# A change to a kernel

A Trainium2 kernel in raw Bass. Each change is traced through the code before it is run; then its result is given, and at the end why.

## The inputs

From the reference program:

~~~python
D_MODEL = 1024
BATCH = 1
SEQ = 256
DEPTH = 1
HEAD_DIM = 64
SWA_Q_HEADS = 8
SWA_KV_HEADS = 2
SWA_GROUP = SWA_Q_HEADS // SWA_KV_HEADS
WINDOW = 128
FOX_HEADS = 4
MLA_HEADS = 4
MLA_Q_RANK = 256
MLA_KV_RANK = 128
MLA_NOPE_DIM = 64
MLA_ROPE_DIM = 32
MLA_V_DIM = 64
ROPE_THETA = 10000.0
REL_BUCKETS = 32
REL_MAX_DIST = 128
D_FF = 2816
CONV_WIDTH = 3
Q_BLOCK = 128
EPS = 1e-6
NEG_INF = -1e30
SWA_WIDTH = SWA_Q_HEADS * HEAD_DIM
FOX_WIDTH = FOX_HEADS * HEAD_DIM
MLA_WIDTH = MLA_HEADS * MLA_V_DIM
MIX_WIDTH = SWA_WIDTH + FOX_WIDTH + MLA_WIDTH
SWA_COLS = (SWA_Q_HEADS + 2 * SWA_KV_HEADS) * HEAD_DIM
FOX_COLS = 3 * FOX_HEADS * HEAD_DIM + FOX_HEADS
MLA_COLS = MLA_Q_RANK + MLA_KV_RANK + MLA_ROPE_DIM
IN_COLS = SWA_COLS + FOX_COLS + MLA_COLS
MLA_QK_DIM = MLA_NOPE_DIM + MLA_ROPE_DIM
DEPTH_2 = 2
N_SB_HEADS = 8
N_MOBA_HEADS = 8
N_ATT_HEADS = N_SB_HEADS + N_MOBA_HEADS
ATT_W = N_ATT_HEADS * HEAD_DIM
SB_QBLOCK = 128
MOBA_BLOCK = 256
MOBA_TOPK = 3
NEG = -1e30
def setup_inputs(seed=0):
    out = dict(first_inputs(seed))
    for name, value in second_inputs(seed + 1).items():
        if name != "x":
            out[name + "_2"] = value
    return out
def setup_inputs(seed=0):
    import zlib
    import numpy as np
    out = dict(_drawn_inputs(seed))
    spreads = {}
    factors = {'swa_sinks': 3.27, 'conv_b': 2.961, 'ret_gn_2': 4.108}
    for name, (base, spread) in spreads.items():
        noise = np.random.default_rng([zlib.crc32(name.encode()), seed]).standard_normal(out[name].shape)
        drawn = base * np.exp(spread * noise) if base else spread * noise
        out[name] = __import__('jax').numpy.asarray(drawn.astype(out[name].dtype))
    for name, factor in factors.items():
        out[name] = (out[name] * factor).astype(out[name].dtype)
    return out
~~~

## The kernel

This version passes the check below. Parts that the changes do not touch are left out, as marked.

~~~python
import math
from contextlib import ExitStack
import concourse.bass as bass
import numpy as np
from concourse import mybir
F32 = mybir.dt.float32
F32R = mybir.dt.float32r
ACT = mybir.ActivationFunctionType
ALU = mybir.AluOpType
P = 128
S = 256
D = 1024
DT = D // P
FF = 2816
FT = FF // P
# ... lines 16 to 18 left out
NEG = -1e30
HD = 64
# ... lines 21 to 27 left out
UNROLL = 4
# ... lines 29 to 45 left out
        self.name, self.n, self.kt, self.nb, self.per_unit = name, n, kt, nb, per_unit
        self.chunk0, self.unit0 = chunk0, unit0
        self.units = {"w_in": W_IN_UNITS, "w_out": W_OUT_UNITS}.get(name, n // per_unit)
# ... lines 49 to 68 left out
    out, chunk, unit = {}, 0, 0
    for name, n, kt, nb, per in PHASES:
        ph = out[name] = Phase(name, n, kt, nb, per, chunk, unit)
        chunk, unit = chunk + n, unit + ph.units
    return out
PH = lay_out_phases()
ORDER = list(PH.values())
CHUNKS = sum(ph.n for ph in ORDER)
def phase_of(chunk):
    for ph in ORDER:
        if chunk < ph.chunk0 + ph.n:
# ... lines 80 to 87 stand in the diff
    for at, steps_, f in ADA_STEPS:
        if at == name:
            return n + sum(f(i) for i in range(c))
        n += sum(f(i) for i in range(steps_))
def ada_here(name, c):
    return ADA_AT[name](c) if name in ADA_AT else 0
COLS = {}
# ... lines 95 to 102 left out
ARENA = 17152
ADA0 = ARENA - 2 * CHUNK
EARLY = [("y", 2048), ("sq", 2048)]
# ... lines 106 to 108 left out
FFN = EARLY + [("u", 1024), ("g", 512), ("hid", 512)]
ATT2 = [("q", 2048), ("k", 2048), ("v", 2048)] + TAB2 + [("z", 384 * 8), ("s", 1152)]
RET = [("q", 2048), ("k", 2048), ("v", 4096)] + TAB3 + [("inner", 1536), ("t", 2048), ("sq", 1024), ("g", 2048), ("rb", S)]
# ... lines 112 to 114 left out
class Step:
    def __init__(self, j, i=None):
        self.j, self.i = j, i
    def n(self, f):
        if self.i is None:
            return f(self.j)
        by = f(self.j + UNROLL) - f(self.j)
        return self.i * by + f(self.j) if by else f(self.j)
# ... lines 123 to 136 left out
PRE, LATENT, GROUP, GROUP_F, POST, FFNPRE, FFNPOST, L0, L0F, L1, L1F, FINAL = range(12)
AHEAD = {FFNPRE: "up", L0: "qkv", L0F: "gu0", L1: "ret_in", L1F: "gu1"}
SPLIT_AHEAD = {norm: PH[name].chunk0 + 1 for norm, name in AHEAD.items()}
# ... lines 140 to 143 left out
def scaled_before(norm):
    return sum(norm_tiles(i) for i in range(norm))
def tiles_before(norm):
    return sum(norm_tiles(i) for i in SPLITS if i < norm)
def x_before(norm):
    return sum(norm_tiles(i) for i in RESIDUALS if i < norm)
def groups_before(norm):
# ... lines 151 to 159 stand in the diff
    for g, n in enumerate(NORM_GROUPS[norm]):
# ... lines 161 to 167 left out
def build(nc, dram):
    ctx = ExitStack()
    with ctx:
        def sb(name, n, dt=F32, parts=P):
            return ctx.enter_context(nc.sbuf_tensor(name, [parts, n], dt))
        def sem(name):
            return ctx.enter_context(nc.semaphore(name))
# ... lines 175 to 181 stand in the diff
        ident, ones = sb("ident", P), sb("ones", S)
        mod = sb("mod", 96)
        gscale = sb("gscale", 32)
# ... lines 185 to 190 left out
        arena = sb("arena", ARENA)
        cond_silu = arena[:, ADA0 - D:ADA0]
        ada_raw = [arena[:, ADA0 + i * CHUNK:ADA0 + (i + 1) * CHUNK] for i in range(2)]
        def parts(table, end=ADA0 - D):
# ... lines 195 to 200 left out
        e0, a1, ff, a2, rt = parts(EARLY), parts(ATT1), parts(FFN), parts(ATT2), parts(RET, ARENA)
# ... lines 202 to 207 left out
        def col(name, j, n=1, rows=P):
            o = COLS[name][0]
            return cols[0:rows, o + j:o + j + n]
        psum = [ctx.enter_context(nc.psum_tensor(f"psum{i}", [P, 512], F32)) for i in range(8)]
        lin, sco, tra, att = psum[0:2], psum[2:4], psum[4:6], psum[6:8]
        ssum, rbc = sco[0][:, 0:6], sco[1][:, 0:S]
# ... lines 214 to 222 left out
        hi_ready, split_ready, half_done = sem("hi_ready"), sem("split_ready"), sem("half_done")
        row_done = sem("row_done")
        lin_free = [sem(f"lin_free{i}") for i in range(2)]
        mla_units, v_rows, gate_turned = sem("mla_units"), sem("v_rows"), sem("gate_turned")
        post_done, post_out = sem("post_done"), sem("post_out")
        ada_in = [sem(f"ada_in{i}") for i in range(2)]
        ada_sum, ada_out, cond_in, cond_ready = (sem(n) for n in ("ada_sum", "ada_out", "cond_in", "cond_ready"))
        ones_filled, band_ps, band_ready = sem("ones_filled"), sem("band_ps"), sem("band_ready")
        sq_ready, ssum_ready, pre_added = sem("sq_ready"), sem("ssum_ready"), sem("pre_added")
# ... lines 232 to 237 stand in the diff
            "rot_ready", "rot_done", "f_in", "f_ln", "f_ready"))
        scores, scores_read, exps, probs, trans, trans_out, pv, att_out, o_hi, o_tiles = (sem(n) for n in (
            "scores", "scores_read", "exps", "probs", "trans", "trans_out", "pv", "att_out", "o_hi", "o_tiles"))
        z_ready, z_masked, z_neg, z_exp, z_ln, lm_ready, z_sum, z_sticks, stick = (sem(n) for n in (
            "z_ready", "z_masked", "z_neg", "z_exp", "z_ln", "lm_ready", "z_sum", "z_sticks", "stick"))
        conv_in, conv_tap, gelu_ready, hid_ready, hid_hh, hid_tiles = (sem(n) for n in (
            "conv_in", "conv_tap", "gelu_ready", "hid_ready", "hid_hh", "hid_tiles"))
        ret_rot, ret_s, ret_inner, v_centred, ret_o, ret_sq, ret_added, ret_ssum, ret_ms, ret_root, ret_diag, ret_rbc = (
            sem(n) for n in ("ret_rot", "ret_s", "ret_inner", "v_centred", "ret_o", "ret_sq", "ret_added", "ret_ssum", "ret_ms",
                             "ret_root", "ret_diag", "ret_rbc"))
        ret_t, ret_y, ret_hh, ret_tiles = (sem(n) for n in ("ret_t", "ret_y", "ret_hh", "ret_tiles"))
        def units_done(eng, unit):
            for b in range(2):
                n = (unit + 1 - b) // 2
                if n > 0:
                    eng.wait_ge(lin_free[b], n)
# ... lines 254 to 256 left out
        def leave(ins, unit):
            return ins.then_inc(lin_free[unit % 2], 1)
        def v3(ap, n):
            return ap.rearrange("p (a b) -> p a b", a=n)
        def over(ap, n):
# ... lines 262 to 268 stand in the diff
            LATENT: (a1["lat"], a1["s"], a1["lat"], lambda k: col("qlat", k) if k < 2 else col("kvlat", 0), no_shift, hid_hi, hid_lo),
# ... lines 270 to 277 left out
        for i, layer, which in ((L0, 0, 0), (L0F, 0, 3), (L1, 1, 0), (L1F, 1, 3)):
# ... lines 279 to 284 stand in the diff
        causal = (mask[:, 0:P], mask[:, P:384])
        v_rows1, v_mla = v3(a1["v"], 2), v3(a1["v_m"], 2)
        def swa_head(n):
            bias = a1["bias"][:, n * S:(n + 1) * S]
# ... lines 289 to 334 left out
        DVE_MASK, DVE_SOFTPLUS, DVE_REST = {5: B0, 6: B1}, {9: B0, 10: B1}, {10: B0, 11: B1}
# ... lines 336 to 341 stand in the diff
            return lin[(PH["w_out"].unit0 + p) % 2] if p < W_OUT_UNITS else sco[p - W_OUT_UNITS]
        block = ctx.enter_context(nc.Block())
        @block.sync
        def _(sp):
# ... lines 346 to 351 left out
            def load_ada(step, f):
                slot = f(step.j) % 2
                if f(step.j) >= 2:
                    sp.wait_ge(ada_out, step.n(lambda c: f(c) - 1))
                sp.dma_start(ada_raw[slot], dram["ada"][bass.ds(step.n(lambda c: f(c) * P), P), :]).then_inc(ada_in[slot], 16)
# ... lines 357 to 365 left out
            def phase(ph):
                load = weights_of(ph)
                def one(step):
                    load(step)
                    if ph.name == "w_in" and step.j == 1:
# ... lines 371 to 377 stand in the diff
                        load(Step(c))
# ... lines 379 to 394 stand in the diff
                sp.wait_ge(x_tiles, x_before(FINAL) + k + DT // 2)
                cut = slice(k * S, (k + DT // 2) * S)
                sp.dma_start(dram["out"][:, cut], e0["y"][:, cut]).then_inc(y_out, 16)
            sp.wait_ge(y_out, 32)
        @block.gpsimd
        def _(pool):
# ... lines 401 to 423 left out
            pool.wait_ge(band_out, 16)
# ... lines 425 to 433 stand in the diff
                        nc.gpsimd.tensor_tensor(rt["sq"][:, 0:512], rt["sq"][:, 0:512], rt["sq"][:, 512:1024], ALU.add)\
# ... lines 435 to 438 left out
        def _(act):
            chain = [0]
            def link(ins):
                chain[0] += 1
                ins.then_inc(act_chain, 1)
                act.wait_ge(act_chain, chain[0])
# ... lines 445 to 464 left out
            def root(i):
# ... lines 466 to 481 stand in the diff
                    square(i, k)
            act.wait_ge(ones_filled, 1)
            nc.scalar.activation(busy[:, :], ones[:, :], ACT.Copy).then_inc(busy_ready, 1)
# ... lines 485 to 702 left out
            def down_step(step):
                if step.j or step.i is not None:
                    hi(ph.chunk0 + step.j + 1, step if step.i is not None else None, ph)
                if step.j >= 2 and step.j % 2 == 0:
                    out_unit(Step(step.j - 1, step.i))
# ... lines 708 to 754 left out
            def round_pair(j, pair):
                act.wait_ge(pv, HEADS1 + 2 * j + 2)
                nc.scalar.activation(h_hi[:, j * S:(j + 1) * S], att[pair % 2][:, 0:S], ACT.Copy).then_inc(o_hi, 1)
            def square_unit(ph, norm, unit, step=Step(0)):
                at = (lambda f: f(unit)) if step.i is None else (lambda f: step.n(lambda c: f(c // 2 - 2)))
# ... lines 760 to 766 stand in the diff
# ... lines 767 to 781 left out
            nc.scalar.activation(two(a2["pT"], n - 1), tra[(n - 1) % 2][:, 0:384], ACT.Copy).then_inc(trans_out, 1)
            round_pair(7, PAIRS1 + 7)
# ... lines 784 to 795 stand in the diff
                    act.wait_ge(half_done, step.n(lambda c: 2 * (ph.chunk0 + c)))
# ... lines 797 to 812 stand in the diff
                square_unit(ph, norm, DT - 2)
                if norm in SPLIT_AHEAD:
# ... lines 815 to 828 stand in the diff
# ... lines 829 to 846 left out
            def ret_round(h):
                for m in range(2):
                    act.wait_ge(ret_y, 2 * h + m + 1)
# ... lines 850 to 856 stand in the diff
# ... lines 857 to 866 left out
# ... lines 867 to 881 stand in the diff
        @block.tensor
        def _(pe):
            def three(out, w, hc, lc, start, stop):
                nc.tensor.matmul(out, w[0], hc, start=start, stop=False, skip_group_check=True)
                nc.tensor.matmul(out, w[0], lc, start=False, stop=False, skip_group_check=True)
                return nc.tensor.matmul(out, w[1], hc, start=False, stop=stop, skip_group_check=True)
            def weights(chunk, step, ph):
                pe.wait_ge(split_ready, step.n(lambda c: 2 * (ph.chunk0 + c) + 1))
                s = chunk % SPLIT_SLOTS
# ... lines 891 to 901 stand in the diff
                blocks = ph.nb * ph.kt
                cut2 = ph.halves(j)[1][0] // P
                order = [(b, k) for b in range(ph.nb) for k in range(ph.kt)]
# ... lines 905 to 907 left out
                for n, (b, k) in enumerate(order):
# ... lines 909 to 918 left out
                    first = n == 0 if first_tiles is not None else k == 0
                    ins = three(bank[:, b * S:(b + 1) * S], (whi[:, cut], wlo[:, cut]), r_hi[:, t], r_lo[:, t],
                                start=first and j % ph.per_unit == 0,
# ... lines 922 to 928 stand in the diff
                for r in range(2):
# ... lines 930 to 934 left out
                    for k in range(4):
# ... lines 936 to 946 stand in the diff
                        elif r == 0 and k == 3 and not first:
# ... lines 948 to 971 left out
            def spread(i):
                for g in range(len(NORM_GROUPS[i])):
                    for r in range(2):
                        pe.wait_ge(diag_ready, 2 * (groups_before(i) + g) + r + 1)
                        at = slice((2 * g + r) * P, (2 * g + r + 1) * P)
                        ins = nc.tensor.matmul(spread_bank(i, g)[:, r * P:(r + 1) * P], ones[:, 0:P], diag[:, at], start=True, stop=True)
                ins.then_inc(rbc_ready, 1)
            def norm(i, wait=8, chain=14, tiles=8, bank=tra[1]):
                sums(i, wait, bank)
                keep_busy(chain, bank)
                spread(i)
                keep_busy(tiles, bank)
# ... lines 984 to 1232 left out
            for b in range(DT):
                if b == DT // 2:
                    second_half(ph, Step(4))
                for k in range(2):
# ... lines 1237 to 1240 left out
                    if k == 0 and b in (3, 7):
                        ins.then_inc(half_done, 1)
                if b % 2:
# ... lines 1244 to 1249 stand in the diff
                steps(pe, ph.n, 1, 1, lambda s: by_feature(ph, s) if s.i is not None or s.j else None)
            def down_phase(name, base):
                ph = PH[name]
                def one(step):
                    if step.i is None and step.j < 2:
                        pe.wait_ge(hid_tiles, base + HALF * (step.j + 1))
                    by_feature(ph, step, rhs=(hid_hi, hid_lo), k0=lambda c: HALF * (c % 2))
# ... lines 1257 to 1307 left out
            ph = PH["att_o"]
# ... lines 1309 to 1318 stand in the diff
                out = sco[h % 2]
                pe.wait_ge(ret_rot, 4 + h + 1)
# ... lines 1321 to 1349 left out
            def ret_spread(h):
                if h:
                    pe.wait_ge(ret_t, h)
                for r in range(2):
                    pe.wait_ge(ret_diag, 2 * h + r + 1)
# ... lines 1355 to 1366 stand in the diff
                    ret_spread(at_spread(c))
                if at_values(c) is not None:
                    ret_values(at_values(c))
# ... lines 1370 to 1377 stand in the diff
        def _(dve):
            chain = [0]
            def link(ins):
                chain[0] += 1
                ins.then_inc(dve_chain, 1)
                dve.wait_ge(dve_chain, chain[0])
# ... lines 1384 to 1438 left out
            def norm_h(i, meanwhile=None):
                rstd(i)
                if meanwhile:
                    meanwhile()
                tiles_of(i)
# ... lines 1444 to 1465 left out
            def pieces(name, step):
                for m in range(ada_here(name, step.j)):
                    piece(step, lambda c, m=m: ada_before(name, c) + m)
# ... lines 1469 to 1488 left out
            ROT_BANK = [tra[0], side] + att + att
            ROT_TMP = [a1["f_q"], a1["f_k"]] + [a2["rot"]] * 4
# ... lines 1491 to 1497 left out
                nc.vector.tensor_tensor_reduce(s[:, 0:P], out[:, 0:P], head["bias"][0], 1.0, first, ALU.add, ALU.max, hs[:, 0:1])
                link(nc.vector.tensor_tensor_reduce(s[:, P:384], out[:, P:384], head["bias"][1], 1.0, first, ALU.add, ALU.max,
                                                    hs[:, 1:2]))
# ... lines 1501 to 1532 left out
                    nc.vector.tensor_tensor_reduce(s[:, 0:P], sco[h][:, 0:P], head["bias"][0], 1.0, first, ALU.add, ALU.max, top[:, 0:1])
                    link(nc.vector.tensor_tensor_reduce(s[:, P:384], sco[h][:, P:384], head["bias"][1], 1.0, first, ALU.add, ALU.max,
                                                        top[:, 1:2]))
# ... lines 1536 to 1634 left out
            def product(step, lag, base, up):
                j = step.j - lag
                dve.wait_ge(gelu_ready, step.n(lambda c: base + c - lag + 1))
                return tt(ff["hid"][:, S * (j % 2):S * (j % 2) + S], up, ff["g"][:, S * (j % 2):S * (j % 2) + S], ALU.mult)
            def rest(step, lag, base):
                j = step.j - lag
                dve.wait_ge(hid_hh, step.n(lambda c: base + c - lag + 1))
                cut = bass.ds(step.n(lambda c: (c - lag) * S), S)
                tt(hid_lo[:, cut], ff["hid"][:, S * (j % 2):S * (j % 2) + S], hid_hi[:, cut].bitcast(F32), ALU.subtract)\
                    .then_inc(hid_tiles, 1)
# ... lines 1645 to 1656 left out
            def down_step(ph, step, out):
                if step.j or step.i is not None or out is not None:
                    lo(ph.chunk0 + step.j + 1, step if step.i is not None else None, ph)
                if out is not None and step.j >= 2 and step.j % 2 == 0:
                    out(Step(step.j - 1, step.i))
                pieces(ph.name, step)
# ... lines 1663 to 1667 left out
            def gain(i):
                n = (L0, L0F, L1, L1F).index(i)
# ... lines 1670 to 1676 stand in the diff
                    u = (step.j + 1) // ph.per_unit - 1
                    dve.wait_ge(half_done, step.n(lambda c: 2 * (ph.chunk0 + c + 1)))
# ... lines 1679 to 1721 left out
            softmax_heads(heads2, HEADS1, a2, lambda j: pair_to_split(PAIRS_SB + j), stick_pairs)
# ... lines 1723 to 1774 stand in the diff
# ... lines 1775 to 1807 left out
            def ret_gate(h):
# ... lines 1809 to 1811 left out
                for m in range(2):
                    units_done(dve, ph.unit0 + 16 + 2 * h + m + 1)
                    for f in (2 * m, 2 * m + 1):
                        cut = slice(f * S, (f + 1) * S)
                        ins = stt(t[:, cut], t[:, cut], col("gn", 4 * h + f), g[:, cut], ALU.mult, ALU.mult)
                    ins.then_inc(ret_y, 1)
                for m in range(2):
# ... lines 1819 to 1827 stand in the diff
# ... lines 1828 to 1834 left out
                if c in AT_T:
# ... lines 1836 to 1852 stand in the diff
            dve.wait_ge(rbc_ready, FINAL + 1)
# ... lines 1854 to 1857 left out
    key, query = np.arange(P)[:, None], np.arange(P)[None, :]
# ... lines 1859 to 1930 left out
    order = np.concatenate([np.r_[j * HD:(j + 1) * HD, (4 + j) * HD:(5 + j) * HD] for j in range(4)])
# ... lines 1932 to 1951 left out
    def halves(w):
        a = w.reshape(2, HALF, P, DT, P).transpose(3, 0, 2, 1, 4)
        return np.ascontiguousarray(a).reshape(2 * DT * P, HALF * P)
    arrays["up"] = blocks(paired(i["w_up"][0]))
    arrays["down"] = halves(i["w_down"][0])
    at = [D * part + D // 2 * kind for kind in range(2) for part in range(2)]
    qkv = np.concatenate([i["att_w_qkv_2"][0][:, a:a + D // 2] for a in at] + [i["att_w_qkv_2"][0][:, 2 * D:]], 1)
# ... lines 1959 to 1986 left out
def program(nc, arrays):
# ... lines 1988 to 1990 left out
    rows = nc.dram_tensor("band_rows", (P, 8 * BAND), F32, kind="Internal")
# ... lines 1992 to 2003 left out
~~~

## The check

Each version is built for the chip and then run in the instruction-level simulator with its race detector on. The run must end, and the outputs must be finite and agree with the reference within bounds. A version can fail by a data race, a semaphore race, a deadlock, NaN or inf, wrong values, a read of memory that it has not written, or a refusal by the build. The simulator fills memory that was never written with NaN and refuses most reads of bytes that still belong to an earlier tile.

## Change 1, to the kernel above

~~~diff
--- before.py
+++ after.py
@@ -80,8 +80,8 @@
             return ph, chunk - ph.chunk0
 ADA_PIECES = 24
 ADA_STEPS = [("w_in", 10, lambda c: int(c in (KA, QA0))), ("up", 22, lambda c: c % 2), ("down", 16, lambda c: c % 2),
-             ("qkv", 12, lambda c: int(c < 5)), ("att_o", 4, lambda c: int(c >= 2)),
-             ("gu0", 22, lambda c: int(c % 2 or c == 0)), ("dn0", 16, lambda c: c % 2)]
+             ("qkv", 12, lambda c: int(c < 5)),
+             ("gu0", 22, lambda c: int(c >= 4 and (c % 2 or c in (4, 18, 20)))), ("dn0", 16, lambda c: int(c % 2 or c in (0, 2)))]
 ADA_AT = {name: f for name, _, f in ADA_STEPS}
 def ada_before(name, c):
     n = 0
@@ -151,9 +151,16 @@
     return sum(len(NORM_GROUPS[i]) for i in range(norm))
 def gathered_before(norm):
     return sum(additions(i, n) for i in range(norm) for n in NORM_GROUPS[i])
+DEFERRED = (L0F, L1, L1F)
+DEFERRED_CHUNKS = 2
+ZW = S + 2
+def deferred_before(norm):
+    return sum(i < norm for i in DEFERRED)
 def additions(norm, n):
     if norm in (PRE, GROUP, FFNPRE, L0):
         return 0
+    if norm in DEFERRED:
+        return 5 if norm == L0F else 6
     return max(n - 1 - 3, 0)
 def group_of(norm, k):
     at = 0
@@ -175,7 +182,7 @@
         raw = [sb(f"raw{i}", CHUNK) for i in range(RAW_SLOTS)]
         w_hi = [sb(f"w_hi{i}", CHUNK, F32R) for i in range(SPLIT_SLOTS)]
         w_lo = [sb(f"w_lo{i}", CHUNK, F32R) for i in range(SPLIT_SLOTS)]
-        h_hi, h_lo = sb("h_hi", DT * S, F32R), sb("h_lo", DT * S, F32R)
+        h_hi, h_lo = sb("h_hi", DT * ZW, F32R), sb("h_lo", DT * ZW, F32R)
         hid_hi, hid_lo = sb("hid_hi", FT * S, F32R), sb("hid_lo", FT * S, F32R)
         x = sb("x", DT * S)
         cols = sb("cols", NCOLS)
@@ -232,6 +239,8 @@
         ms_ready, root_ready = sem("ms_ready"), sem("root_ready")
         diag_ready, rbc_ready, t_ready = sem("diag_ready"), sem("rbc_ready"), sem("t_ready")
         hh_ready, h_tiles, x_tiles = sem("hh_ready"), sem("h_tiles"), sem("x_tiles")
+        gain_ready, z_shift_hi, z_shift_lo, z_hh, z_tiles = (sem(n) for n in ("gain_ready", "z_shift_hi", "z_shift_lo", "z_hh", "z_tiles"))
+        rbc_copied, first_left, settled = sem("rbc_copied"), sem("first_left"), sem("settled")
         sq_added, busy_ready = sem("sq_added"), sem("busy_ready")
         dve_chain, act_chain = sem("dve_chain"), sem("act_chain")
         rot_ready, rot_done, f_in, f_ln, f_ready = (sem(n) for n in (
@@ -262,7 +271,7 @@
             return ap.unsqueeze(1).to_broadcast([ap.shape[0], n, ap.shape[1]])
         def mod_col(layer, which, k):
             return mod[:, 48 * layer + 8 * which + k:48 * layer + 8 * which + k + 1]
-        hh, hl = h_hi[:, :], h_lo[:, :]
+        hh, hl = h_hi[:, 0:DT * S], h_lo[:, 0:DT * S]
         no_shift = lambda k: None
         NORM = {
             PRE: (x[:, :], e0["sq"], e0["y"], lambda k: col("pre", k), no_shift, hh, hl),
@@ -279,6 +288,32 @@
             NORM[i] = (x[:, :], e0["sq"], e0["y"],
                        lambda k, i=i: gscale[:, 8 * (L0, L0F, L1, L1F).index(i) + k:8 * (L0, L0F, L1, L1F).index(i) + k + 1],
                        lambda k, layer=layer, which=which: mod_col(layer, which, k), hh, hl)
+        RET_IN_AT = FT - DT
+        NORM[L1] = NORM[L1][:5] + (hid_hi[:, RET_IN_AT * S:], hid_lo[:, RET_IN_AT * S:])
+        Z_IN = {L0F: (hid_hi, hid_lo), L1: (h_hi, h_lo), L1F: (hid_hi, hid_lo)}
+        Z_PARTS = {L0F: ((0, DT, FT * S - DT * ZW),), L1: ((0, DT, 0),), L1F: ((0, 5, 2 * DT * S), (5, DT, 4 * S))}
+        rbc_copy = arena[:, 6144:6144 + S]
+        def z_cut(i, k, lo_, n=S):
+            parts_ = Z_PARTS[i]
+            first, _, at = parts_[0] if len(parts_) == 1 or k < parts_[0][1] else parts_[1]
+            return Z_IN[i][lo_][:, bass.ds((k - first) * ZW + at, n)]
+        def z_shift(i, lo_, part):
+            first, end, at = Z_PARTS[i][part]
+            return v3(Z_IN[i][lo_][:, at:at + (end - first) * ZW], end - first)[:, :, S:ZW]
+        def shifts(i, part):
+            which = (L0, L0F, L1, L1F).index(i)
+            at, (first, end, _) = 48 * (which // 2) + 24 * (which % 2), Z_PARTS[i][part]
+            return mod[:, at + first:at + end].unsqueeze(2).to_broadcast([P, end - first, ZW - S])
+        def z_parts_before(i):
+            return sum(len(Z_PARTS[j]) for j in DEFERRED if j < i)
+        def gains(i, k):
+            return gscale[:, bass.ds(k + 8 * (L0, L0F, L1, L1F).index(i), 1)]
+        def settled_chunk(c):
+            return arena[:, 6144 + S + 2 * ZW * c:6144 + S + 2 * ZW * (c + 1)]
+        def settled_tile(c, b):
+            return settled_chunk(c)[:, b * ZW:b * ZW + S]
+        def shift_sum(c, b):
+            return settled_chunk(c)[:, b * ZW + S:b * ZW + S + 1]
         def half(ap, tile, h):
             return ap[HD * h:HD * h + HD, tile * S:(tile + 1) * S]
         mask = a1["mask"]
@@ -336,6 +371,7 @@
         DVE_ROTATE = {7: (0, 1), 8: (2,), 9: (3,)}
         ACT_EXP, ACT_LN, ACT_WEIGHTS = {6: B0, 7: B1}, {8: B0, 9: B1}, {11: B0}
         stick_bank = lambda n: (sco + tra)[n % 4][:, 0:384]
+        start_banks = (tra, att)
         def rotated(r):
             return a2["q" if r < 2 else "k"][:, (4 + r % 2 * 2) * S:(6 + r % 2 * 2) * S]
         def out_bank(p):
@@ -371,7 +407,7 @@
                         sp.dma_start(cond_silu, dram["cond"]).then_inc(cond_in, 16)
                     if ph.name == "w_in" and step.j == 2:
                         sp.dma_start(arena[:, TAB1_AT:TAB1_AT + dram["tab1"].shape[1]], dram["tab1"]).then_inc(tab1_in, 16)
-                    for m in range(ada_here(ph.name, step.j) if ph.name != "att_o" else 0):
+                    for m in range(ada_here(ph.name, step.j)):
                         load_ada(step, lambda c, m=m: ada_before(ph.name, c) + m)
                 if ph.name == "qkv":
                     for c in range(ph.n):
@@ -379,16 +415,13 @@
                         for m in range(ada_here(ph.name, c - 2) if c >= 2 else 0):
                             load_ada(Step(c - 2), lambda c, m=m: ada_before(ph.name, c) + m)
                 else:
-                    steps(sp, ph.n, 4, 0, one)
+                    steps(sp, ph.n, 6 if ph.name == "gu0" else 4, 0, one)
             for ph in ORDER:
                 if ph.name == "up":
                     sp.wait_ge(h_tiles, tiles_before(FFNPRE))
                     sp.dma_start(arena[:, TAB2_AT:TAB2_AT + dram["tab2"].shape[1]], dram["tab2"]).then_inc(tab2_in, 16)
                 if ph.name == "gu0":
                     sp.wait_ge(o_tiles, 8)
-                    for c in range(PH["att_o"].n):
-                        for m in range(ada_here("att_o", c)):
-                            load_ada(Step(c), lambda c, m=m: ada_before("att_o", c) + m)
                     sp.dma_start(arena[:, TAB3_AT:TAB3_AT + dram["tab3"].shape[1]], dram["tab3"]).then_inc(tab3_in, 16)
                 phase(ph)
             for k in (0, DT // 2):
@@ -425,9 +458,18 @@
             pool.dma_start(dram["band_rows"], dram["band_repeat"]).then_inc(band_out, 16)
             pool.wait_ge(band_out, 32)
             pool.dma_start(v3(a1["bias"], 8), dram["band_skew"]).then_inc(bias_in, 16)
+            def settle(i, ph):
+                pool.wait_ge(rbc_copied, deferred_before(i) + 1)
+                for c in range(DEFERRED_CHUNKS):
+                    pool.wait_ge(first_left, 4 * deferred_before(i) + 2 * c + 2)
+                    for b in range(2):
+                        nc.gpsimd.tensor_tensor(settled_tile(c, b), settled_tile(c, b), rbc_copy, ALU.mult)\
+                            .then_inc(settled, 1)
             for i in range(len(NORM_GROUPS)):
                 if i != PRE:
                     add_squares(i)
+                if i in DEFERRED:
+                    settle(i, PH[AHEAD[i]])
                 if i == L1:
                     for h in range(RET_H):
                         pool.wait_ge(ret_sq, 2 * h + 2)
@@ -466,16 +508,18 @@
                 n = 2 * len(NORM_GROUPS[i])
                 act.wait_ge(ms_ready, i + 1)
                 nc.scalar.activation(stat[:, 6:6 + n], stat[:, 0:n], ACT.Sqrt).then_inc(root_ready, 1)
+            def round_tile(i, k):
+                _, _, tmp, _, shift, dst, _ = NORM[i]
+                cut = slice(k * S, (k + 1) * S)
+                act.wait_ge(t_ready, scaled_before(i) + k + 1)
+                if shift(k) is None:
+                    ins = nc.scalar.activation(dst[:, cut], tmp[:, cut], ACT.Copy)
+                else:
+                    ins = nc.scalar.activation(dst[:, cut], tmp[:, cut], ACT.Identity, bias=shift(k))
+                ins.then_inc(hh_ready, 1)
             def round_h(i):
-                _, _, tmp, _, shift, dst, _ = NORM[i]
                 for k in range(norm_tiles(i)):
-                    cut = slice(k * S, (k + 1) * S)
-                    act.wait_ge(t_ready, scaled_before(i) + k + 1)
-                    if shift(k) is None:
-                        ins = nc.scalar.activation(dst[:, cut], tmp[:, cut], ACT.Copy)
-                    else:
-                        ins = nc.scalar.activation(dst[:, cut], tmp[:, cut], ACT.Identity, bias=shift(k))
-                    ins.then_inc(hh_ready, 1)
+                    round_tile(i, k)
             def square_residual(i, residual):
                 for k in range(DT):
                     act.wait_ge(x_tiles, x_before(residual) + k + 1)
@@ -760,7 +804,31 @@
                 act.wait_ge(lin_free[(ph.unit0 + unit) % 2], at(lambda u: (ph.unit0 + u) // 2 + 1))
                 w = DT // ph.units * S
                 cut = bass.ds(at(lambda u: u * w), w)
+                if norm in DEFERRED:
+                    for b in range(w // S):
+                        k = at(lambda u: u * (w // S) + b)
+                        nc.scalar.activation(z_cut(norm, k, 0), x[:, bass.ds(k * S, S)], ACT.Identity, scale=gains(norm, k))\
+                            .then_inc(z_hh, 1)
                 nc.scalar.activation(NORM[norm][1][:, cut], x[:, cut], ACT.Square).then_inc(sq_ready, w // S)
+            def round_shift(i, part=0):
+                act.wait_ge(gain_ready, (L0, L0F, L1, L1F).index(i) + 1)
+                nc.scalar.activation(z_shift(i, 0, part), shifts(i, part), ACT.Copy).then_inc(z_shift_hi, 1)
+            def leave_first(ph, c):
+                act.wait_ge(half_done, 2 * (ph.chunk0 + c + 1))
+                for b in range(2):
+                    nc.scalar.activation(settled_chunk(c)[:, b * ZW:(b + 1) * ZW], start_banks[c][b][:, 0:ZW], ACT.Copy)\
+                        .then_inc(first_left, 1)
+            def start_deferred(i):
+                ph = PH[AHEAD[i]]
+                root(i)
+                act.wait_ge(rbc_ready, i + 1)
+                nc.scalar.activation(rbc_copy, rbc, ACT.Copy).then_inc(rbc_copied, 1)
+                leave_first(ph, 0)
+                for k in range(DT):
+                    round_tile(i, k)
+                    if k in (2, 3):
+                        hi(ph.chunk0 + 2, ahead=k - 2)
+                leave_first(ph, 1)
             round_pair(0, PAIRS1)
             round_pair(1, PAIRS1 + 1)
             base = HEADS1
@@ -784,12 +852,16 @@
             ph = PH["att_o"]
             for c in range(ph.n):
                 hi(ph.chunk0 + c + 1)
+                if c == 0:
+                    round_shift(L0F)
                 if c >= 2:
                     square_unit(ph, L0F, c - 2)
             square_unit(ph, L0F, 2)
             hi(SPLIT_AHEAD[L0F], ahead=0)
             warm_root(L0F)
             square_unit(ph, L0F, 3)
+            hi(SPLIT_AHEAD[L0F], ahead=1)
+            start_deferred(L0F)
             def swiglu(ph):
                 def silu(step):
                     j = step.j - 1
@@ -797,16 +869,28 @@
                     nc.scalar.activation(ff["g"][:, S * (j % 2):S * (j % 2) + S], lin[(ph.unit0 + j) % 2][:, 0:S], ACT.Silu)\
                         .then_inc(gelu_ready, 1)
                 def step_(step):
+                    if step.i is None and step.j < 3:
+                        return
                     hi(ph.chunk0 + step.j + 1, step if step.i is not None else None, ph)
-                    if step.j >= 1:
-                        silu(step)
-                        round_hid(step, 1, ph.unit0)
-                steps(act, ph.n, 2, 1, step_)
+                    silu(step)
+                    round_hid(step, 1, ph.unit0)
+                def silu_settled(c):
+                    act.wait_ge(settled, 4 * deferred_before(L0F if ph.name == "gu0" else L1F) + 2 * c + 1)
+                    nc.scalar.activation(ff["g"][:, S * c:S * c + S], settled_tile(c, 0), ACT.Silu, bias=shift_sum(c, 0))\
+                        .then_inc(gelu_ready, 1)
+                silu_settled(0)
+                hi(ph.chunk0 + 3)
+                round_hid(Step(1), 1, ph.unit0)
+                silu_settled(1)
+                round_hid(Step(2), 1, ph.unit0)
+                steps(act, ph.n, 4, 1, step_)
                 silu(Step(ph.n))
                 round_hid(Step(ph.n), 1, ph.unit0)
             def down(ph, norm):
                 def one(step):
                     hi(ph.chunk0 + step.j + 1, step if step.i is not None else None, ph)
+                    if step.i is None and step.j == 0 and norm in DEFERRED:
+                        round_shift(norm)
                     if step.j >= 4 and step.j % 2 == 0:
                         square_unit(ph, norm, step.j // 2 - 2, step)
                 steps(act, ph.n, 4, 1, one)
@@ -815,14 +899,10 @@
                     hi(SPLIT_AHEAD[norm], ahead=0)
                 warm_root(norm)
                 square_unit(ph, norm, DT - 1)
-            root(L0F)
-            hi(SPLIT_AHEAD[L0F], ahead=1)
-            round_h(L0F)
             swiglu(PH["gu0"])
             down(PH["dn0"], L1)
-            root(L1)
             hi(SPLIT_AHEAD[L1], ahead=1)
-            round_h(L1)
+            start_deferred(L1)
             ph = PH["ret_in"]
             def ret_unit(c):
                 bank = lin[(ph.unit0 + c) % 2]
@@ -850,7 +930,7 @@
                     t = (4 * h + 2 * m) * S
                     y = rt["t"][:, D * (h % 2) + 512 * m:D * (h % 2) + 512 * m + 512]
                     nc.scalar.activation(hid_hi[:, t:t + 512], y, ACT.Copy).then_inc(ret_hh, 1)
-            for c in range(ph.n + 1):
+            for c in range(2, ph.n + 1):
                 if c < ph.n:
                     hi(ph.chunk0 + c + 1)
                 if c > 8:
@@ -867,15 +947,19 @@
             ph = PH["ret_o"]
             for c in range(ph.n):
                 hi(ph.chunk0 + c + 1)
+                if c == 0:
+                    round_shift(L1F)
+                if c == ph.n - 1:
+                    act.wait_ge(half_done, 2 * (ph.chunk0 + c) + 1)
+                    round_shift(L1F, 1)
                 if c >= 2:
                     square_unit(ph, L1F, c - 2)
             square_unit(ph, L1F, ph.n - 2)
             hi(SPLIT_AHEAD[L1F], ahead=0)
             warm_root(L1F)
             square_unit(ph, L1F, ph.n - 1)
-            root(L1F)
             hi(SPLIT_AHEAD[L1F], ahead=1)
-            round_h(L1F)
+            start_deferred(L1F)
             swiglu(PH["gu1"])
             down(PH["dn1"], FINAL)
             root(FINAL)
@@ -891,11 +975,11 @@
                 return w_hi[s], w_lo[s]
             def second_half(ph, step):
                 pe.wait_ge(split_ready, step.n(lambda c: 2 * (ph.chunk0 + c) + 2))
-            def by_feature(ph, step, first_tiles=None, rhs=None, k0=lambda c: 0, midway=None):
+            def by_feature(ph, step, first_tiles=None, rhs=None, k0=lambda c: 0, midway=None, free=True):
                 j = step.j
                 f = lambda c: (c + ph.per_unit) // ph.per_unit - 1
                 whi, wlo = weights(ph.chunk0 + j, step, ph)
-                if j % ph.per_unit == 0:
+                if j % ph.per_unit == 0 and free:
                     unit_free(pe, ph, step, f)
                 bank = lin[(ph.unit0 + f(j)) % 2]
                 r_hi, r_lo = rhs or (h_hi, h_lo)
@@ -922,7 +1006,7 @@
                                 stop=(k == ph.kt - 1 and j % ph.per_unit == ph.per_unit - 1))
                     if at in (cut2 - 1, blocks - 1):
                         ins.then_inc(half_done, 1)
-            def by_wide_row(ph, c, midway=None):
+            def by_wide_row(ph, c, midway=None, rhs=(h_hi, h_lo), k0=0):
                 weights_of = weights(ph.chunk0 + c, Step(c), ph)
                 whi, wlo = weights_of
                 first, c0 = c % 2 == 0, c - c % 2
@@ -936,11 +1020,11 @@
                         if r == 0 and k == 2:
                             second_half(ph, Step(c))
                         w = slice(k * 512, (k + 1) * 512)
-                        t = (k + 4 * (c % 2)) * S + r * P
-                        nc.tensor.matmul(bank[:, :], h_hi[:, t:t + P], whi[:, w], start=first and k == 0, stop=False,
+                        t = (k0 + k + 4 * (c % 2)) * S + r * P
+                        nc.tensor.matmul(bank[:, :], rhs[0][:, t:t + P], whi[:, w], start=first and k == 0, stop=False,
                                          skip_group_check=True)
-                        nc.tensor.matmul(bank[:, :], h_hi[:, t:t + P], wlo[:, w], start=False, stop=False, skip_group_check=True)
-                        ins = nc.tensor.matmul(bank[:, :], h_lo[:, t:t + P], whi[:, w], start=False, stop=not first and k == 3,
+                        nc.tensor.matmul(bank[:, :], rhs[0][:, t:t + P], wlo[:, w], start=False, stop=False, skip_group_check=True)
+                        ins = nc.tensor.matmul(bank[:, :], rhs[1][:, t:t + P], whi[:, w], start=False, stop=not first and k == 3,
                                                skip_group_check=True)
                         if r == 1 and k in (1, 3):
                             ins.then_inc(half_done, 1)
@@ -1244,6 +1328,39 @@
                     ins.then_inc(post_done, 1)
             norm(POST, bank=turned[1])
             norm(FFNPRE, 16)
+            def start_chunk(ph, c, i, hooks={}):
+                whi, wlo = weights(ph.chunk0 + c, Step(c), ph)
+                cut2, blocks, half_at = ph.halves(c)[1][0] // P, 2 * DT, 0
+                order = [(b, k) for b in range(2) for k in range(DT)]
+                if c == 0:
+                    order.sort(key=lambda o: o[1])
+                for n, (b, k) in enumerate(order):
+                    if n in hooks:
+                        hooks[n]()
+                    at = b * DT + k
+                    if at >= cut2 and half_at == 0:
+                        half_at = 1
+                        second_half(ph, Step(c))
+                    if c == 0 and b == 0:
+                        pe.wait_ge(z_tiles, DT * deferred_before(i) + k + 1)
+                    cut = slice(at * P, at * P + P)
+                    ins = three(start_banks[c][b][:, 0:ZW], (whi[:, cut], wlo[:, cut]), z_cut(i, k, 0, ZW), z_cut(i, k, 1, ZW),
+                                k == 0, k == DT - 1)
+                    if at in (cut2 - 1, blocks - 1):
+                        ins.then_inc(half_done, 1)
+            def deferred_phase(name, i, sums_at, rhs=None, k0=lambda c: 0):
+                ph = PH[name]
+                pe.wait_ge(settled, 4 * deferred_before(i))
+                pe.wait_ge(z_shift_lo, z_parts_before(i) + len(Z_PARTS[i]))
+                start_chunk(ph, 0, i, {sums_at: lambda: sums(i), sums_at + 5: lambda: spread(i)})
+                start_chunk(ph, 1, i)
+                for c in (2, 3):
+                    pe.wait_ge(lin_free[(ph.unit0 + c) % 2], (ph.unit0 + c) // 2 - 1)
+                    by_feature(ph, Step(c), (h_tiles, tiles_before(i)) if c == 2 else None, rhs=rhs, k0=k0, free=False)
+            def swiglu_phase(name, i, sums_at):
+                ph = PH[name]
+                deferred_phase(name, i, sums_at)
+                steps(pe, ph.n, 4, 1, lambda s: by_feature(ph, s) if s.i is not None or s.j >= 4 else None)
             def up_phase(name, i):
                 ph = PH[name]
                 by_feature(ph, Step(0), (h_tiles, tiles_before(i)))
@@ -1309,10 +1426,10 @@
             for c in range(ph.n):
                 by_feature(ph, Step(c), (o_tiles, 0) if c == 0 else None)
             pe.wait_ge(scores_read, HEADS1 + HEADS2)
-            norm(L0F)
-            up_phase("gu0", L0F)
+            swiglu_phase("gu0", L0F, 10)
             down_phase("dn0", FT)
-            norm(L1)
+            ret_rhs, ret_at = (hid_hi, hid_lo), RET_IN_AT
+            deferred_phase("ret_in", L1, 8, ret_rhs, lambda c: ret_at)
             ph = PH["ret_in"]
             rv = v3(rt["v"], 2)
             def ret_scores(h):
@@ -1355,12 +1472,12 @@
                     ins = nc.tensor.matmul(ret_rbc_of(h)[:, r * P:(r + 1) * P], ones[:, 0:P], diag[:, r * P:(r + 1) * P],
                                            start=True, stop=True)
                 ins.then_inc(ret_rbc, 1)
-            for c in range(ph.n):
+            for c in range(4, ph.n):
                 sums_of = (lambda h=at_sums(c): ret_sums(h)) if at_sums(c) is not None else None
                 if ph.row(c):
-                    by_wide_row(ph, c, midway=sums_of)
+                    by_wide_row(ph, c, sums_of, ret_rhs, ret_at)
                 else:
-                    by_feature(ph, Step(c), (h_tiles, tiles_before(L1)) if c == 0 else None, midway=sums_of)
+                    by_feature(ph, Step(c), midway=sums_of, rhs=ret_rhs, k0=lambda c: ret_at)
                 if c in AT_SCORES:
                     ret_scores(AT_SCORES[c])
                 if at_spread(c) is not None:
@@ -1370,8 +1487,7 @@
             ph = PH["ret_o"]
             for c in range(ph.n):
                 by_feature(ph, Step(c), (ret_tiles, 0) if c == 0 else None, rhs=(hid_hi, hid_lo))
-            norm(L1F)
-            up_phase("gu1", L1F)
+            swiglu_phase("gu1", L1F, 8)
             down_phase("dn1", 2 * FT)
             norm(FINAL)
         @block.vector
@@ -1670,7 +1786,40 @@
                 layer, which = n // 2, 1 + 3 * (n % 2)
                 dve.wait_ge(ada_out, ADA_PIECES * layer + 4 * (which + 1))
                 at = 48 * layer + 8 * which
-                link(stt(gscale[:, 8 * n:8 * n + 8], mod[:, at:at + 8], 1.0, col("norms2", 8 * n, 8), ALU.add, ALU.mult))
+                stt(gscale[:, 8 * n:8 * n + 8], mod[:, at:at + 8], 1.0, col("norms2", 8 * n, 8), ALU.add, ALU.mult).then_inc(gain_ready, 1)
+                dve.wait_ge(gain_ready, n + 1)
+            def shift_rest(i, part=0):
+                dve.wait_ge(z_shift_hi, z_parts_before(i) + part + 1)
+                tt(z_shift(i, 1, part), shifts(i, part), z_shift(i, 0, part).bitcast(F32), ALU.subtract).then_inc(z_shift_lo, 1)
+            def z_rest(i, ph, unit, step=Step(0)):
+                at = (lambda f: f(unit)) if step.i is None else (lambda f: step.n(lambda c: f(c // 2 - 2)))
+                w = DT // ph.units
+                for b in range(w):
+                    k = at(lambda u: u * w + b)
+                    dve.wait_ge(z_hh, at(lambda u: DT * deferred_before(i) + u * w + b + 1))
+                    stt(z_cut(i, k, 1), x[:, bass.ds(k * S, S)], gains(i, k), z_cut(i, k, 0).bitcast(F32), ALU.mult, ALU.subtract)\
+                        .then_inc(z_tiles, 1)
+            def norm_deferred(i):
+                ph = PH[AHEAD[i]]
+                lo(SPLIT_AHEAD[i], ahead=0)
+                lo(SPLIT_AHEAD[i], ahead=1)
+                rstd(i)
+                _, _, tmp, gain_, shift, hi_, lo_ = NORM[i]
+                dve.wait_ge(rbc_copied, deferred_before(i) + 1)
+                def scale(k):
+                    cut = slice(k * S, (k + 1) * S)
+                    stt(tmp[:, cut], x[:, cut], gain_(k), rbc_copy, ALU.mult, ALU.mult).then_inc(t_ready, 1)
+                def rest_of(k):
+                    cut = slice(k * S, (k + 1) * S)
+                    dve.wait_ge(hh_ready, tiles_before(i) + k + 1)
+                    stt(lo_[:, cut], tmp[:, cut], shift(k), hi_[:, cut].bitcast(F32), ALU.add, ALU.subtract).then_inc(h_tiles, 1)
+                scale(0)
+                for k in range(DT):
+                    if k + 1 < DT:
+                        scale(k + 1)
+                    rest_of(k)
+                    if k in (2, 3):
+                        lo(ph.chunk0 + 2, ahead=k - 2)
             def residual_units(ph, layer, which):
                 w = 2 // ph.per_unit if ph.nb == 2 else 1
                 def out(step):
@@ -1723,52 +1872,79 @@
             ph = PH["att_o"]
             out = residual_units(ph, 0, 2)
             dve.wait_ge(ada_out, 12)
+            gain(L0F)
             for c in range(ph.n):
                 lo(ph.chunk0 + c + 1)
+                if c == 0:
+                    shift_rest(L0F)
                 if c:
                     out(Step(c - 1))
-                pieces(ph.name, Step(c))
-            lo(SPLIT_AHEAD[L0F], ahead=0)
+                if c >= 2:
+                    z_rest(L0F, ph, c - 2)
+            z_rest(L0F, ph, 2)
             out(Step(ph.n - 1))
-            units_done(dve, ph.unit0 + ph.units)
-            gain(L0F)
-            norm_h(L0F)
-            lo(SPLIT_AHEAD[L0F], ahead=1)
-            def swiglu(ph, base):
+            z_rest(L0F, ph, 3)
+            norm_deferred(L0F)
+            def swiglu(ph, base, i):
                 def one(step):
                     c = step.j
+                    if step.i is None and c < 3:
+                        return
                     if c < ph.n:
                         lo(ph.chunk0 + c + 1, step if step.i is not None else None, ph)
-                    if c >= 1:
-                        bank = (ph.unit0 + c - 1) % 2
-                        product(step, 1, base, lin[bank][:, S:2 * S]).then_inc(lin_free[bank], 1)
-                        rest(step, 1, base)
+                    bank = (ph.unit0 + c - 1) % 2
+                    product(step, 1, base, lin[bank][:, S:2 * S]).then_inc(lin_free[bank], 1)
+                    rest(step, 1, base)
                     if c < ph.n:
                         pieces(ph.name, step)
-                steps(dve, ph.n, 2, 1, one)
+                lo(ph.chunk0 + 3)
+                for c in range(DEFERRED_CHUNKS):
+                    dve.wait_ge(gelu_ready, base + c + 1)
+                    dve.wait_ge(settled, 4 * deferred_before(i) + 2 * c + 2)
+                    leave(stt(ff["hid"][:, S * c:S * c + S], settled_tile(c, 1), shift_sum(c, 1), ff["g"][:, S * c:S * c + S],
+                              ALU.add, ALU.mult), ph.unit0 + c)
+                    rest(Step(c + 1), 1, base)
+                steps(dve, ph.n, 6 if ph.name == "gu0" else 4, 1, one)
                 one(Step(ph.n))
-            def down(ph, layer):
+            def down(ph, layer, i=None):
                 out = residual_units(ph, layer, 5)
+                def one(step):
+                    lo(ph.chunk0 + step.j + 1, step if step.i is not None else None, ph)
+                    if i is not None and step.i is None and step.j == 0:
+                        shift_rest(i)
+                    if step.j >= 2 and step.j % 2 == 0:
+                        out(Step(step.j - 1, step.i))
+                    if i is not None and step.j >= 4 and step.j % 2 == 0:
+                        z_rest(i, ph, step.j // 2 - 2, step)
+                    pieces(ph.name, step)
                 dve.wait_ge(ada_out, ADA_PIECES * (layer + 1))
-                steps(dve, ph.n, 4, 1, lambda s: down_step(ph, s, out))
-                if layer == 0:
-                    lo(SPLIT_AHEAD[L1], ahead=0)
+                if i is not None:
+                    gain(i)
+                steps(dve, ph.n, 4, 1, one)
+                if i is not None:
+                    z_rest(i, ph, DT - 2)
                 out(Step(ph.n - 1))
-            swiglu(PH["gu0"], FT)
-            down(PH["dn0"], 0)
-            units_done(dve, PH["dn0"].unit0 + PH["dn0"].units)
-            gain(L1)
-            norm_h(L1)
-            lo(SPLIT_AHEAD[L1], ahead=1)
+                if i is not None:
+                    z_rest(i, ph, DT - 1)
+            swiglu(PH["gu0"], FT, L0F)
+            down(PH["dn0"], 0, L1)
+            norm_deferred(L1)
             ph = PH["ret_in"]
             dve.wait_ge(tab3_in, 16)
             def ret_rotary(c):
                 bank = v3(lin[(ph.unit0 + c) % 2][:, :], 2)
                 to = v3(rt["q" if c < 4 else "k"][:, c % 4 * 512:c % 4 * 512 + 512], 2)
                 rot = v3(rt["rot"], 2)
-                dve.wait_ge(half_done, 2 * (ph.chunk0 + c + 1))
-                link(tt(to, bank, over(rt["cos"], 2), ALU.mult))
-                leave(tt(rot, bank, over(rt["sin"], 2), ALU.mult), ph.unit0 + c)
+                if c < DEFERRED_CHUNKS:
+                    dve.wait_ge(settled, 4 * deferred_before(L1) + 2 * c + 2)
+                    for by, out_ in (("cos", to), ("sin", rot)):
+                        for b in range(2):
+                            ins = stt(out_[:, b, :], settled_tile(c, b), shift_sum(c, b), rt[by], ALU.add, ALU.mult)
+                    leave(ins, ph.unit0 + c)
+                else:
+                    dve.wait_ge(half_done, 2 * (ph.chunk0 + c + 1))
+                    link(tt(to, bank, over(rt["cos"], 2), ALU.mult))
+                    leave(tt(rot, bank, over(rt["sin"], 2), ALU.mult), ph.unit0 + c)
                 dve.wait_ge(lin_free[(ph.unit0 + c) % 2], (ph.unit0 + c) // 2 + 1)
                 tt(to[:, 0, :], to[:, 0, :], rot[:, 1, :], ALU.subtract)
                 tt(to[:, 1, :], to[:, 1, :], rot[:, 0, :], ALU.add).then_inc(ret_rot, 1)
@@ -1819,9 +1995,11 @@
                     to = slice((4 * h + 2 * m) * S, (4 * h + 2 * m) * S + 512)
                     dve.wait_ge(ret_hh, 2 * h + m + 1)
                     tt(hid_lo[:, to], t[:, 512 * m:512 * m + 512], hid_hi[:, to].bitcast(F32), ALU.subtract).then_inc(ret_tiles, 2)
-            for c in range(ph.n + 1):
+            for c in range(2, ph.n + 1):
                 if c < ph.n:
                     lo(ph.chunk0 + c + 1)
+                if c == 2:
+                    ret_rotary(0)
                 if 1 <= c <= 8:
                     ret_rotary(c - 1)
                 if c in AT_DECAY:
@@ -1836,17 +2014,22 @@
                     ret_scale(AT_T[c])
             ph = PH["ret_o"]
             out = residual_units(ph, 1, 2)
+            gain(L1F)
             for c in range(ph.n):
                 lo(ph.chunk0 + c + 1)
+                if c == 0:
+                    shift_rest(L1F)
                 if c:
                     out(Step(c - 1))
-            lo(SPLIT_AHEAD[L1F], ahead=0)
+                if c == ph.n - 1:
+                    shift_rest(L1F, 1)
+                if c >= 2:
+                    z_rest(L1F, ph, c - 2)
+            z_rest(L1F, ph, ph.n - 2)
             out(Step(ph.n - 1))
-            units_done(dve, ph.unit0 + ph.units)
-            gain(L1F)
-            norm_h(L1F)
-            lo(SPLIT_AHEAD[L1F], ahead=1)
-            swiglu(PH["gu1"], 2 * FT)
+            z_rest(L1F, ph, ph.n - 1)
+            norm_deferred(L1F)
+            swiglu(PH["gu1"], 2 * FT, L1F)
             down(PH["dn1"], 1)
             units_done(dve, PH["dn1"].unit0 + PH["dn1"].units)
             rstd(FINAL)
~~~

### Trace

1. Hunks in order.
- ADA_STEPS: drops `att_o`, moves pieces in `gu0` and `dn0`.
- Constants: DEFERRED, ZW = 258, `additions` 5 or 6.
- Buffers: `h_hi/h_lo` grow to 8*258. New semaphores gain_ready, z_shift_hi, z_shift_lo, z_hh, z_tiles, rbc_copied, first_left, settled.
- Views: z input inside hid or h, `rbc_copy` at arena 6144, settled chunks from 6400. `start_banks = (tra, att)`.
- sync: no `att_o` loads, `gu0` lead 4 becomes 6.
- Pool: `settle`. ACT: `round_tile`, z rounding, `round_shift`, `leave_first`, `start_deferred`, swiglu from chunk 3.
- PE: `free` and `rhs` arguments, `start_chunk`, `deferred_phase`. DVE: `z_rest`, `norm_deferred`, swiglu, down, `ret_rotary`, ret_in and ret_o loops.

2. ADA count. w_in 2, up 11, down 8, qkv 5 make 26. `gu0` has odd c from 5 to 21 (9) plus c = 4, 18, 20, so 12, giving 38. `dn0` has 8 odd plus c = 0, 2, so 10, giving 48 = 2*ADA_PIECES. The static total is right.

3. Are these patterns legal inside a rolled loop? `Step.n` gives `self.i * by + f(self.j)`, and `ada_here(ph.name, step.j)` sees only the first trip's j. Every rolled trip therefore has the piece count of the first, and an irregular c must lie outside the loop. On DVE, `steps(dve, ph.n, 6 ..., 1, one)` has head 6 and tail 1: 15 // 4 = 3 trips, chunks 6..17. Chunks 18..21 stay static, so 18 and 20 count. DVE consumes 12.

4. The same for the loader: `steps(sp, ph.n, 6 if ph.name == "gu0" else 4, 0, one)`. Head 6 and tail 0 leave 16 chunks, exactly 4 trips, chunks 6..21, if the third and fourth arguments are head and tail, which their uses suggest. The body of `steps` is left out. Before the change head 4 gave 18 chunks, a loop 4..19, and the old pattern (odd or 0) was regular there.

5. Loader by hand. c = 4 loads piece 26, c = 5 loads 27. In the loop j = 6 and j = 8 load nothing. j = 7 loads 28 + 2i and j = 9 loads 29 + 2i, so i = 3 loads 34 and 35. Chunks 18 and 20 are represented by j = 6 and j = 8 and load nothing. Pieces 36 and 37 are never loaded in `gu0`. `dn0` starts statically at `ada_before("dn0", 0)` = 38 and waits `ada_out` >= 37.

6. DVE takes 34 at c = 18, 35 at c = 19 and wants 36 at c = 20. The wait inside `piece` is left out, but it must count arrivals on `ada_in[0]`; slot 0 has received pieces up to 34. `ada_out` stands at 36 while sync waits for 37. Each waits for the other. The finding depends on the plain reading of `steps`; the other hunks follow.

7. Could dn0 suffer the same? c = 0, 2 are in head 4, and the loops on both engines start at 4. The remaining odd pattern is two per four chunks. This phase is regular.

8. lin_free. `leave` also runs for the two first chunks, which do not use lin. For c = 2, `(unit0 + c) // 2 - 1` asks for the unit four back, the bank's last real user. For c = 4 the ordinary count u // 2 includes chunk 2. No bank is taken early.

9. Split chunks. ACT makes +1 by `ahead`, +2 in `start_deferred`, +3 by `hi(ph.chunk0 + 3)`, then c = 3 makes +4. DVE matches with `lo(ph.chunk0 + 3)`. In ret_in, c = 2 makes +3 on both. The sequence has no hole.

10. Start order in PE. Sorted by k, n = 14 is (0, 7), at = 7, and raises half_done after all b = 0 tiles; n = 15 ends the chunk. The spread hook at n = 15 (L0F) or n = 13 (L1, L1F) needs diag_ready. DVE reaches `rstd` after z_rest and both `lo` calls, which need earlier chunks only. ACT's `root` precedes `leave_first`. No cycle arises here.

11. Does `sums(i)` put filler matmuls in tra[1] while chunk 0 accumulates there? Its body and defaults are left out. A start=True filler in that bank would clear the written bits, as the Trainium skill's PSUM page states. Nothing printed settles it.

12. Z regions. L0F uses hid 3568..5632; gu0 reaches column 3568 only at tile 13, long after both start chunks. L1 norm tiles sit at hid 3584..5632; ret head 3, m = 1 writes 3584..4096, after `units_done(dve, ph.unit0 + 16 + 2 * h + m + 1)` = unit0 + 24, all of ret_in. That line closes it.

13. L1F part 1 is hid 1024..1798, within tiles 4..7, which ret_o reads in every chunk. `act.wait_ge(half_done, 2 * (ph.chunk0 + c) + 1)` at the last c admits the write once the last chunk's first half is done. With kt = 16 and halves at 8 blocks (table left out) those tiles are finished. DVE follows through z_shift_hi and z_hh.

14. Arena. rbc_copy 6144..6400 and settled chunks to 7432 lie past ff hid, which ends at 6144. They overlap rt["v"] (4096..8192), but v comes from chunks 8 and later, whose PE lin waits need `leave` of units 0 and 1, raised by the DVE instruction that ends those reads. tab3 follows at 8192.

15. Reuse of tra and att. `pe.wait_ge(settled, 4 * deferred_before(i))` is 0 for L0F, where the o_tiles waits of att_o order the earlier pair reads. In ret_in, ret_scores needs ret_rot >= 5, hence rotary(0) and (1), hence settled. Pool reads only SBUF, which is legal.

16. gain. `gain(L0F)` needs ada_out 20 with 26 consumed; `gain(L1)` needs 32 with 38 expected. ACT's gscale and mod reads follow gain_ready. The missing pieces stop the run before that second point.

17. Forecast. The loader's rolled loop over 6..21 drops the pieces of chunks 18 and 20, and DVE and sync then wait on each other at gu0 chunk 20. This is certain on every schedule if `steps` peels only head and remainder. A peeled tail in the unseen body would save it. The filler in step 11 is only possible. A deadlock is the likelier result.

Verdict before the run: it deadlocks (chance of passing: 40 in 100).

### Result

The version deadlocked.

~~~text
DeadlockException: Deadlock detected!
simulate(): machine quiescent with 21 timeline(s) still parked — deadlock:
  core 0 I-10703: parked on SemWait { wait: SyncWait { sync_type: semaphore, id: 126, ant_name: Some("ada_in0"), wait_mode: sem_ge_imm, wait_value: Some(304), wait_reg: None }, receive_overhead_ns: 7 }
  core 0 I-2150: parked on SemWait { wait: SyncWait { sync_type: semaphore, id: 120, ant_name: Some("lin_free1"), wait_mode: sem_ge_imm, wait_value: Some(41), wait_reg: None }, receive_overhead_ns: 8 }
[cut]
~~~

## Trying a fix

Steps 5 and 6 found this: `ada_in0` at 304 is 19 arrivals of 16, so slot 0 lacks piece 36. `lin_free1` at 41 is likely downstream; the message is cut. The loader needs the vector engine's split, with chunks 18 to 21 static; `dn0` is regular.

~~~diff
--- before.py
+++ after.py
@@ -416,5 +416,5 @@
                             load_ada(Step(c - 2), lambda c, m=m: ada_before(ph.name, c) + m)
                 else:
-                    steps(sp, ph.n, 6 if ph.name == "gu0" else 4, 0, one)
+                    steps(sp, ph.n, 6 if ph.name == "gu0" else 4, 1 if ph.name == "gu0" else 0, one)
             for ph in ORDER:
                 if ph.name == "up":
~~~

With head 6 and tail 1 both engines roll chunks 6 to 17, so the loader issues pieces 34 to 37 at chunks 18 to 21 and `dn0` goes on at 38. Each load waits only for a piece whose weight chunks are already loaded, so no new cycle arises. The remaining risk is a fault hidden behind the stop: the filler bank of step 11, or the first run of the L1 and L1F paths. A pass is more likely than not. Chance of passing: 77 in 100.

The patched version failed with a data race.

~~~text
RaceCondition: Single-core race (core 0)
WRITE(arena) without proper synchronization with prior op READ(arena) which is DVE instruction #1078, but this WRITE is only synchronized with DVE instructions through #1076.
Prior Instruction I-11052 : DVE TensorTensor out=[dt.float32@arena_set+256:[[17152, 128], [1, 256]]] in=[dt.float32@arena_set+256:[[17152, 128], [1, 256]], dt.float32@arena_set+11776:[[17152, 128], [1, 256]]] op=AluOpType.add  update:S[ret_rot]++1
[cut]
~~~

### A second try, on top of the first

The first fault is gone: the run passes `gu0` and `dn0`, and a second fault that the deadlock hid shows in `ret_in`. DVE #1078 is the add that ends `ret_rotary(0)`: it adds `rot[:, 0, :]`, at 11776, to `to[:, 1, :]`, at 256, and increments `ret_rot`. The writer is cut, but likely `ret_rotary(1)` writing `rot`: at c == 2 the two calls follow each other. Its last proven DVE point, #1076, is the `leave` instruction, since `dve.wait_ge(lin_free[...])` waits for that only. The old branch had `link` on the cos product, a completion wait behind the previous add; the new branch has none. A repair must wait for #1077 and #1078 before `rot` is rewritten. Linking the last cos product restores this; the branch for later chunks still links.

~~~diff
--- before.py
+++ after.py
@@ -1941,4 +1941,6 @@
                         for b in range(2):
                             ins = stt(out_[:, b, :], settled_tile(c, b), shift_sum(c, b), rt[by], ALU.add, ALU.mult)
+                        if by == "cos":
+                            link(ins)
                     leave(ins, ph.unit0 + c)
                 else:
~~~

The chain wait follows the cos products, which stand behind the add of the previous call, so both reads of `rot` are complete before its next write, as in the old order. `link` uses the vector engine's own counter and waits for an instruction already issued, so it cannot deadlock. The last sine product keeps its single `leave`. Later parts of `ret_in`, the two-part L1F input and `gu1` have not run yet and may hide a further race. Chance of passing: 74 in 100.

The patched version passed the check.

The run confirms both repairs in the simulator; the patched version was not run on a chip. The race message is cut before the writing instruction, so that `ret_rotary(1)` is the writer is inferred from the code and from the pass with only the `link` added. It does not test the `link` without the loader's tail. The patch cures both faults and keeps the deferred norms and the new piece pattern. It gives up one rolled trip of the loader in `gu0`. The `link` also waits in `ret_rotary(0)`, where no earlier rotation reads `rot`; that wait is a little more than needed.

## Why change 1 failed

The deciding rule comes from the code: a rolled loop may hold only a piece pattern that repeats every `UNROLL` chunks, because `ada_here` sees only the first trip's chunk. Before the change the loader's `gu0` pattern was regular past its head. A chip would hang too, since the increments are never issued.

The second rule concerns one engine and one buffer: between two compute instructions of the vector engine, the race detector asks that a write over bytes that the earlier one reads, and that the later one does not itself read, stand behind a wait that covers that read or an explicit drain. The `link` on the cosine product had supplied that wait for every rotation before the change.

The trace in hindsight. The forecast was right, and by the real cause. Step 5 decided it, with step 3 naming the rule and step 6 giving the mutual wait. None of the steps examined the reuse of `rt["rot"]` in the new branch of `ret_rotary`, and the first run stopped before that point; step 14 looked at other overlaps in the arena. Steps 3 to 6 rested on the left-out body of `steps`, and step 6 on the left-out wait in `piece`; the first message bears both readings out. Step 17's doubt about a peeled loader tail is settled too: the failing call had none. The filler doubt of step 11 rests on left-out bodies, and step 13 on an unprinted table; those lines are unchanged in the patched version, which passed its check.

To carry over. When per-chunk work is redistributed in a phase with rolled loops, enumerate for each engine which chunks its head, trips and tail cover, and check that every irregular chunk is static on both the producer and the consumer. When a new branch replaces code that held a completion wait, list which reuse of a buffer that wait protected.
